# A change to a kernel

A Trainium2 kernel in raw Bass. Each change is traced through the code before it is run; then its result is given, and at the end why.

## The inputs

From the reference program:

~~~python
D_MODEL = 1024
BATCH = 1
SEQ = 512
DEPTH = 1
DEC_BATCH = 1
DEC_SEQ = 256
PAST_LEN = 128
HEAD_DIM = 64
H_DIFF = 4
H_DIL = 4
DIL_CONFIGS = ((128, 1), (512, 4), (2048, 16))
N_DIL = len(DIL_CONFIGS)
N_ATTN_HEADS = H_DIFF + N_DIL * H_DIL
DIFF_QK = H_DIFF * 2 * HEAD_DIM
DIFF_V = H_DIFF * 2 * HEAD_DIM
DIL_W = N_DIL * H_DIL * HEAD_DIM
N_BRANCH = 2
W_IN_COLS = 2 * DIFF_QK + DIFF_V + 3 * DIL_W + N_BRANCH * D_MODEL
SPLITS = (DIFF_QK, 2 * DIFF_QK, 2 * DIFF_QK + DIFF_V,
          2 * DIFF_QK + DIFF_V + DIL_W, 2 * DIFF_QK + DIFF_V + 2 * DIL_W,
          2 * DIFF_QK + DIFF_V + 3 * DIL_W)
Q_BLOCK = 128
N_BUCKETS = 32
MAX_DISTANCE = 128
N_GROUPS = 4
E_PER_GROUP = 4
N_EXPERTS = N_GROUPS * E_PER_GROUP
TOP_K = 2
D_EXPERT = 256
EPS = 1e-6
NEG_INF = -1e30
kernel_name = "hybrid_diff_dilated_hmoe_encoder"
_drawn_inputs = setup_inputs
def setup_inputs(seed: int = 0) -> dict:
    key = jax.random.key(seed)
    ks = jax.random.split(key, 24)
    f32 = jnp.float32
    def nrm(k, shape, scale):
        return jax.random.normal(k, shape, f32) * scale
    def gain(k, shape):
        return 1.0 + 0.02 * jax.random.normal(k, shape, f32)
    return {
        "x_prompt": nrm(ks[0], (BATCH, SEQ, D_MODEL), 1.0),
        "x_sample": nrm(ks[1], (DEC_BATCH, DEC_SEQ, D_MODEL), 1.0),
        "rel_bias": nrm(ks[2], (N_BUCKETS, N_ATTN_HEADS), 0.1),
        "norm_mix": gain(ks[3], (DEPTH, D_MODEL)),
        "w_in": nrm(ks[4], (DEPTH, D_MODEL, W_IN_COLS), D_MODEL ** -0.5),
        "lam_q1": nrm(ks[5], (DEPTH, HEAD_DIM), 0.1),
        "lam_k1": nrm(ks[6], (DEPTH, HEAD_DIM), 0.1),
        "lam_q2": nrm(ks[7], (DEPTH, HEAD_DIM), 0.1),
        "lam_k2": nrm(ks[8], (DEPTH, HEAD_DIM), 0.1),
        "subln_g": gain(ks[9], (DEPTH, 2 * HEAD_DIM)),
        "w_branch_a": nrm(ks[10], (DEPTH, DIFF_V, D_MODEL), DIFF_V ** -0.5),
        "w_branch_b": nrm(ks[11], (DEPTH, H_DIL * HEAD_DIM, D_MODEL), (H_DIL * HEAD_DIM) ** -0.5),
        "w_out": nrm(ks[12], (DEPTH, D_MODEL, D_MODEL), D_MODEL ** -0.5),
        "norm_ffn": gain(ks[13], (DEPTH, D_MODEL)),
        "w_group": nrm(ks[14], (DEPTH, D_MODEL, N_GROUPS), D_MODEL ** -0.5),
        "w_router": nrm(ks[15], (DEPTH, N_GROUPS, D_MODEL, E_PER_GROUP), D_MODEL ** -0.5),
        "w_exp_gate": nrm(ks[16], (DEPTH, N_EXPERTS, D_MODEL, D_EXPERT), D_MODEL ** -0.5),
        "w_exp_up": nrm(ks[17], (DEPTH, N_EXPERTS, D_MODEL, D_EXPERT), D_MODEL ** -0.5),
        "w_exp_down": nrm(ks[18], (DEPTH, N_EXPERTS, D_EXPERT, D_MODEL), D_EXPERT ** -0.5),
        "norm_final": gain(ks[19], (D_MODEL,)),
    }
def setup_inputs(seed=0):
    import zlib
    import numpy as np
    out = dict(_drawn_inputs(seed))
    spreads = {}
    factors = {'lam_q1': 44.997, 'subln_g': 2.839, 'norm_final': 8.054, 'norm_ffn': 2.809}
    for name, (base, spread) in spreads.items():
        noise = np.random.default_rng([zlib.crc32(name.encode()), seed]).standard_normal(out[name].shape)
        drawn = base * np.exp(spread * noise) if base else spread * noise
        out[name] = __import__('jax').numpy.asarray(drawn.astype(out[name].dtype))
    for name, factor in factors.items():
        out[name] = (out[name] * factor).astype(out[name].dtype)
    return out
~~~

## The kernel

This version passes the check below. Parts that the changes do not touch are left out, as marked.

~~~python
from contextlib import ExitStack
import concourse.bass as bass
from concourse import mybir
F32 = mybir.dt.float32
F32R = mybir.dt.float32r
U32 = mybir.dt.uint32
I32 = mybir.dt.int32
ACT = mybir.ActivationFunctionType
ALU = mybir.AluOpType
AX = mybir.AxisListType
P = 128
D = 1024
KD = D // P
S_PROMPT, S_SAMPLE = 512, 256
T = S_PROMPT + S_SAMPLE
NT = T // P
TP = S_PROMPT // P
HD = 64
H = 4
N_DIL = 3
# ... lines 21 to 26 left out
SCALE = HD ** -0.5
# ... lines 28 to 42 left out
def tile_columns(block, t):
    return block[:, P * t:P * t + P]
def query_columns(block, t):
    return block[:, P * (NT - 1 - t):P * (NT - t)]
def sequence(t):
    return (0, S_PROMPT) if t < TP else (S_PROMPT, S_SAMPLE)
CHUNKS_IN = [[(VA + 256 * pair, 256)] for pair in range(2)]
for pair in range(2):
    for base in (QA, KA):
        CHUNKS_IN.append([(base + 256 * pair, 256)])
for g in range(N_DIL):
    CHUNKS_IN.append([(VB + 256 * g, 256)])
for pair in range(2):
    for g in range(N_DIL):
        CHUNKS_IN.append([(QB + 256 * g + P * pair, P), (KB + 256 * g + P * pair, P)])
GATE_ORDER = [4, 5, 6, 7, 0, 1, 2, 3]
for j in GATE_ORDER:
    CHUNKS_IN.append([(GA + P * j, P), (GB + P * j, P)])
N_IN = len(CHUNKS_IN)
DIFF_Q = [0, 1, 4, 5]
DIFF_K = [2, 3, 6, 7]
DIL_Q = [[8, 10, 0], [2, 4, 6]]
DIL_K = [[9, 11, 1], [3, 5, 7]]
GATE_A = [0, 2, 4, 6, 12, 14, 8, 10]
GATE_B = [b + 1 for b in GATE_A]
SHARED = 3
def combined(t):
    return 2 * (t + 1) - max(0, t + 1 - SHARED)
HALVES = [("vd", pair, i) for pair in range(2) for i in range(2)]
for pair in range(2):
    HALVES += [("q", DIFF_Q[2 * pair]), ("q", DIFF_Q[2 * pair + 1])]
    HALVES += [("k", DIFF_K[2 * pair]), ("k", DIFF_K[2 * pair + 1])]
for g in range(N_DIL):
    HALVES += [("vl", g, 0), ("vl", g, 1)]
for pair in range(2):
    for g in range(N_DIL):
        HALVES += [("q", DIL_Q[pair][g]), ("k", DIL_K[pair][g])]
# ... lines 80 to 102 stand in the diff
WORK_BY_VECTOR = {"xt", "score", "sub"}
MAIN = [("half", s) for s in range(N_SLOTS)] + [("b", j) for j in range(KD)] + [("a", j) for j in range(KD)]
MAIN_NO = {m: n for n, m in enumerate(MAIN)}
MAIN_BY_VECTOR = {"a", "b"}
N_CHUNKS = N_IN + 3 + 4
# ... lines 108 to 116 stand in the diff
def raw_count(c):
    return 16 * sum(len(CHUNKS_IN[i]) if i < N_IN else 1 for i in range(c % 2, c + 1, 2))
def bias_count(n):
    return 16 * sum(BIAS_DMAS[i] for i in range(n % 2, n + 1, 2))
def build(nc, x_prompt, x_sample, rel_bias, norm_mix, w_in, lam_q1, lam_k1, lam_q2, lam_k2, subln_g,
          w_branch_a, w_branch_b, w_out, norm_ffn, w_group, w_router, w_exp_gate, w_exp_up,
          w_exp_down, norm_final, c_onehot, c_mats, c_small, y_prompt, y_sample):
    ctx = ExitStack()
    vec_dram = nc.dram_tensor("bias_vectors", [16, VEC], F32)
    h2_dram = nc.dram_tensor("h2_rows", [T, D], F32)
    x1_dram = nc.dram_tensor("x1_rows", [T, D], F32)
    y_dram = nc.dram_tensor("expert_rows", [(E + OV_MAX) * P, D], F32)
    with ctx:
        def sem(name):
            return ctx.enter_context(nc.semaphore(name))
        def misc(name, shape, dt=F32):
            return ctx.enter_context(nc.sbuf_tensor(name, shape, dt))
        ident = misc("ident", [P, P])
        ones = misc("ones", [P, P])
        eps = misc("eps", [P, 1])
        ss = misc("ss", [P, 3, NT])
        mx = misc("mx", [P, 2, 2])
        nmx = misc("nmx", [P, 2, 2])
        den = misc("den", [P, 2, 2])
        rden = misc("rden", [P, 2, 2])
        lam4 = misc("lam4", [P, 4, HD])
        lamp = misc("lamp", [P, 2, HD])
        lams = misc("lams", [P, 4])
        subg = misc("subg", [P, 2])
        base = -(-nc.sbuf_base // 64) * 64
        def at(name, shape, dt, offset):
            return nc.alloc_sbuf_tensor_at(name, shape, dt, offset=base + offset)
        A_HT = 0
        A_W = A_HT + 2 * KD * T * 4
        A_BLK = A_W + 6 * 8192
        A_OA = A_BLK + 16 * T * 4
        A_OB = A_OA + H * T * 4
        A_ATT = A_OB + 2 * T * 4
# ... lines 155 to 157 left out
        A_PT = A_P + 2 * 4096
# ... lines 159 to 165 left out
        blk = at("blk", [P, 16, T], F32, A_BLK)
        v_diff = at("v_diff", [P, NT, 512], F32, A_BLK + 12 * T * 4)
        oa = at("oa", [P, H, T], F32, A_OA)
        ob = at("ob", [P, 2, T], F32, A_OB)
        v_dil = at("v_dil", [P, N_DIL, NT, 256], F32, A_ATT)
        bias = at("bias", [P, 2, BIAS_W], F32, A_BIAS)
        prob = at("prob", [P, 2, 1024], F32, A_P)
        prob_t = at("prob_t", [P, 2, T], F32, A_PT)
# ... lines 174 to 180 left out
        oa_hi = at("oa_hi", [P, H, T], F32R, A_ATT)
        oa_lo = at("oa_lo", [P, H, T], F32R, A_ATT + 12288)
        ob_hi = at("ob_hi", [P, 2, T], F32R, A_ATT + 24576)
        ob_lo = at("ob_lo", [P, 2, T], F32R, A_ATT + 30720)
        rms = at("rms", [P, H, T], F32, A_P)
# ... lines 186 to 247 left out
        s_work = sem("s_work")
        s_work_a = sem("s_work_a")
# ... lines 250 to 259 left out
        s_max = sem("s_max")
        s_exp = sem("s_exp")
        s_prob = sem("s_prob")
        s_vst = sem("s_vst")
        s_sq = sem("s_sq")
        s_var = sem("s_var")
        s_rms = sem("s_rms")
# ... lines 267 to 293 left out
        s_eraw = [[sem(f"s_eraw{c}_{i}") for i in range(2)] for c in range(3)]
# ... lines 295 to 334 left out
        xp_v, yp_v = (a[0].rearrange("(p r) d -> r p d", r=TP) for a in (x_prompt, y_prompt))
        xs_v, ys_v = (a[0].rearrange("(p r) d -> r p d", r=NT - TP) for a in (x_sample, y_sample))
        def rows_of(t):
            return xp_v[t] if t < TP else xs_v[t - TP]
        def out_rows(t):
            return yp_v[t] if t < TP else ys_v[t - TP]
# ... lines 341 to 346 left out
        def used(c):
# ... lines 348 to 353 left out
            hf, kh = divmod(c - CH_O, 2)
# ... lines 355 to 364 left out
        def _(sp):
            def load_chunk(c):
# ... lines 367 to 369 left out
                if c < N_IN:
                    at0, n = 0, len(CHUNKS_IN[c])
                    for first, cols in CHUNKS_IN[c]:
                        sp.dma_start(e8(dst)[:, :, at0:at0 + cols],
                                     w_in_v[:, :, first:first + cols]).then_inc(s_raw[c % 2], 16)
                        at0 += cols
# ... lines 376 to 378 left out
                elif c < CH_O:
                    src, k = wa_v[:, :, 512 * (c - CH_A):512 * (c - CH_A) + 512], 4
                else:
                    half, kh = divmod(c - CH_O, 2)
# ... lines 383 to 396 left out
            for i, v in enumerate((lam_q1, lam_k1, lam_q2, lam_k2)):
# ... lines 398 to 418 left out
            def store_y(r, j):
                sp.wait_ge(s_y, r * 2 + (j + 1))
                sp.nop()
                sp.dma_start(y_rows[:, bass.ds(r * 2 + j, 1) if not isinstance(r, int) else slice(j, j + 1), :],
# ... lines 423 to 437 left out
                for c in range(3):
                    load_expert(j, 0, j, c)
            sp.wait_ge(s_fill, 16)
            loops = loop_count(sp)
            sp.wait_ge(s_gathers, 2)
            def tile(r, j):
                load_tile(r, j + 4, (0, 1))
                store_y(r, j - 1)
                load_tile(r, j + 3, (2,))
            load_tile(0, 4, (0, 1))
            with sp.Fori(0, loops) as r:
                tile(r, 1)
                tile(r, 2)
            store_y(loops, 0)
            load_tile(loops, 4, (2,))
            store_y(loops, 1)
            for c in range(3):
                sp.wait_ge(s_elo[c], loops * 2 + 4)
                sp.nop()
            for t in range(NT):
                sp.dma_start(x1[:, t, :], x1_dram.ap()[P * t:P * t + P, :]).then_inc(s_x1back, 16)
            for j in range(2, 5):
                store_y(loops, j)
            sp.wait_ge(s_yout[0], loops * 16 + 16 * 3)
            sp.sem_inc(s_ystored, 1)
            sp.wait_ge(s_yout[1], loops * 16 + 16 * 2)
            sp.sem_inc(s_ystored, 1)
            for t in range(NT):
                sp.wait_ge(s_y3, t + 1)
                sp.dma_start(out_rows(t), x1[:, t, :]).then_inc(s_out, 16)
            sp.wait_ge(s_out, 16 * NT)
        @block.gpsimd
        def _(gp):
            gp.memset(ones[:, :], 1.0).then_inc(s_gps, 1)
            gp.memset(eps[:, :], EPS).then_inc(s_gps, 1)
            gp.wait_ge(s_gps, 2)
            gp.memset(table[32:33, :], NEG).then_inc(s_gps, 1)
# ... lines 475 to 485 stand in the diff
                gp.dma_start(b[:, 0:k * P].rearrange("p (r j) -> p r j", r=k),
                             bass.AP(vec, first, [[1, P], [256, k], [1, P]])).then_inc(done, 16)
                gp.dma_start(b[:, k * P:(2 * k - 1) * P].rearrange("p (r j) -> p r j", r=k - 1),
                             bass.AP(vec, first + 1, [[1, P], [256, k - 1], [1, P]])).then_inc(done, 16)
                if dil:
                    far = (8 + h) * VEC + (SEC_SAMPLE_D4 if short else SEC_D4)
                    at0 = (2 * k - 1) * P
                    gp.dma_start(b[:, at0:at0 + 2 * P].rearrange("p (g j) -> p g j", g=2),
                                 bass.AP(vec, far, [[1, P], [4 * VEC + 256, 2], [1, P]])).then_inc(done, 16)
            gp.wait_ge(s_vec_out, 16)
            for n in range(4 * H):
                load_bias(n)
            gp.wait_ge(s_mlo, KD // 2)
            for t in range(NT):
                gp.dma_start(x1[:, t, :], rows_of(t)).then_inc(s_xre, 16)
            gp.wait_ge(s_main, MAIN_NO[("a", KD - 1)] + 1)
            gp.memset(y_sb[:, 0, :], 0.0).then_inc(s_gps, 1)
            gp.dma_start(w_rt[:, :, 0:4], wg_v).then_inc(s_small, 16)
            for g in range(N_GROUPS):
                gp.dma_start(w_rt[:, :, 4 + 4 * g:8 + 4 * g], wr_v[:, :, g, :]).then_inc(s_small, 16)
            gp.dma_start(mats[:, :], c_mats[1]).then_inc(s_small, 16)
            gp.dma_start(small[:, :], c_small).then_inc(s_small, 16)
            gp.wait_ge(s_mlo, KD)
            gp.dma_start(gain2[:, :], norm_ffn.partition_broadcast(P)).then_inc(s_small, 16)
            def gather(r, j):
                if late(r, j, 2):
                    gp.wait_ge(s_xtr, r * 2 + (j - 1))
                gp.tensor_copy(column[:, j % 2:j % 2 + 1], table_u[:, bass.ds(r * 2 + j, 1)]).then_inc(s_column, 1)
                gp.wait_ge(s_column, r * 2 + (j + 1))
                gp.sem_inc(s_gathers, 1)
                gp.indirect_dma_start(xg[:, j % 2, :], None, h2_dram.ap(),
                                      bass.IndirectOffsetOnAxis(ap=column[:, j % 2:j % 2 + 1], axis=0)).then_inc(s_xg[j % 2], 16)
            def split_lo_part(r, j, c):
                lo, hi = e_lo[:, j % 2, c, :], e_hi[:, j % 2, c, :]
                if not late(r, j, SET + 1):
                    gp.wait_ge(s_elo[c], r * 2 + j)
                    gp.wait_ge(s_ehi[c], r * 2 + (j + 1))
# ... lines 523 to 562 left out
        def _(pe):
            def score_ready(u):
                dil, h, t = UNITS[u]
                if t or h % 2:
                    return
                mine = (DIL_Q[h // 2] + DIL_K[h // 2]) if dil else (DIFF_Q[h:h + 2] + DIFF_K[h:h + 2])
                pe.wait_ge(s_main_a, 1 + max(i for i, half in enumerate(HALVES) if half[0] in ("q", "k")
                                             and half[1] in mine and (i < DIL_HALF) != dil))
            def work_item(kind, i):
                n = WORK_NO[(kind, i)]
                if n >= 2:
                    by_v, count = emptied(WORK, n - 2, WORK_BY_VECTOR)
                    pe.wait_ge(s_work_v if by_v else s_work_a, count)
                return work[n % 2]
            def main_item(kind, i):
                n = MAIN_NO[(kind, i)]
                if n >= 2:
                    by_v, count = emptied(MAIN, n - 2, MAIN_BY_VECTOR)
                    pe.wait_ge(s_main_v if by_v else s_main_a, count)
                return main[n % 2]
            def turn_x(t):
                ps = work_item("xt", t)
# ... lines 585 to 589 left out
                last.then_inc(s_work, 1)
            def vectors(i):
                ps = work_item("vec", i)
                if i == 0:
                    pe.wait_ge(s_onehot, 16 * 2)
                    pe.wait_ge(s_gps, 3)
                for c in range(1024 * i, min(1024 * (i + 1), VEC), 512):
                    last = pe.matmul(ps[0:16, c - 1024 * i:c - 1024 * i + 512], table[:, :], onehot[:, c:c + 512],
                                     start=True, stop=True)
                last.then_inc(s_work, 1)
            def passes(out, pairs, first=True, final=True):
                n = len(pairs)
                for i, ((s_hi, s_lo), (m_hi, m_lo)) in enumerate(pairs):
                    pe.matmul(out, s_hi, m_hi, start=(first and i == 0), stop=False)
                    pe.matmul(out, s_hi, m_lo, start=False, stop=False)
                    last = pe.matmul(out, s_lo, m_hi, start=False, stop=(final and i == n - 1))
                return last
            def half(s):
                c, j = divmod(s, 2)
                if j == 0:
                    pe.wait_ge(s_wlo, c + 1)
                kind = HALVES[s][0]
                ps = main_item("half", s)
                hi, lo = e8(w_hi[:, c % 2, :]), e8(w_lo[:, c % 2, :])
                if kind in ("q", "k", "gate"):
                    cols = slice(P * j, P * j + P)
                    for a, b in ((0, 512), (512, T)):
                        last = passes(ps[:, a:b], [((hi[:, k, cols], lo[:, k, cols]),
                                                    (ht_hi[:, k, a:b], ht_lo[:, k, a:b])) for k in range(KD)])
                else:
                    for i in range(3):
                        t = 3 * j + i
                        if s < 2:
                            pe.wait_ge(s_work_v, t + 1)
                        last = passes(ps[:, 256 * i:256 * i + 256],
                                      [((tile_columns(ht_hi[:, k, :], t), tile_columns(ht_lo[:, k, :], t)),
                                        (hi[:, k, :], lo[:, k, :])) for k in range(KD)])
                        if s < 2 and t + 2 < NT:
                            turn_x(t + 2)
                last.then_inc(s_main, 1)
            def score(u):
# ... lines 631 to 653 stand in the diff
                pe.wait_ge(s_prob, u + 1)
                for i, c in enumerate(key_columns(u)):
                    last = pe.transpose(ps[:, P * i:P * i + P], prob[:, u % 2, c:c + P], ident[:, :])
                last.then_inc(s_work, 1)
            def key_columns(u):
                dil, h, t = UNITS[u]
                _, S = sequence(t)
                return list(range(0, S, P)) + ([512, 640] if dil else [])
            def pv(u):
                dil, h, t = UNITS[u]
                s0, S = sequence(t)
                ps = work_item("pv", u)
# ... lines 666 to 678 stand in the diff
                pe.wait_ge(s_sq, h + 1)
                for a, b in ((0, 512), (512, T)):
                    last = pe.matmul(ps[:, a:b], ones[:, :], sq[:, h % 2, a:b], start=True, stop=True)
                last.then_inc(s_work, 1)
            turn_x(0)
            turn_x(1)
            for s in range(N_SLOTS):
                for u in SCORES_IN.get(s - 1, []):
# ... lines 687 to 696 stand in the diff
                    sub(h)
            for kind, heads, chunk0 in (("b", 2, CH_B), ("a", 4, CH_A)):
                o_hi, o_lo = (ob_hi, ob_lo) if kind == "b" else (oa_hi, oa_lo)
                pe.wait_ge(s_olo, 1 if kind == "b" else 2)
                for j in range(KD):
                    c = chunk0 if kind == "b" else chunk0 + j // 4
                    if kind == "b" and j == 0 or kind == "a" and j % 4 == 0:
                        pe.wait_ge(s_wlo, c + 1)
                    width = 2048 // heads
                    hi = w_hi[:, c % 2, :].rearrange("p (k n) -> p k n", k=heads)
                    lo = w_lo[:, c % 2, :].rearrange("p (k n) -> p k n", k=heads)
                    at0 = (P * j) % width
                    cols = slice(at0, at0 + P)
                    ps = main_item(kind, j)
                    for a, b in ((0, 512), (512, T)):
                        last = passes(ps[:, a:b], [((hi[:, k, cols], lo[:, k, cols]),
                                                    (o_hi[:, k, a:b], o_lo[:, k, a:b])) for k in range(heads)])
                    last.then_inc(s_main, 1)
            def out_product(hf, kh, t):
                c = CH_O + 2 * hf + kh
                hi = w_hi[:, c % 2, :].rearrange("p (k n) -> p k n", k=4)
                lo = w_lo[:, c % 2, :].rearrange("p (k n) -> p k n", k=4)
                ps, b = out_bank[t]
                if kh == 0 and hf == 0:
                    if t < 2:
                        pe.wait_ge(s_work_v, sum(w[0] in WORK_BY_VECTOR for w in WORK))
                        pe.wait_ge(s_work_a, sum(w[0] not in WORK_BY_VECTOR for w in WORK))
                    else:
                        pe.wait_ge(s_main_v, 2 * KD - 1 + (ps is main[1]))
                if kh == 0 and hf == 1:
                    pe.wait_ge(s_x1, t + 1)
                pairs = [((ht_hi[:, 4 * kh + k, P * t:P * t + P], ht_lo[:, 4 * kh + k, P * t:P * t + P]),
                          (hi[:, k, :], lo[:, k, :])) for k in range(4)]
                last = passes(ps[:, 512 * b:512 * b + 512], pairs, first=(kh == 0), final=(kh == 1))
                if kh == 1:
                    last.then_inc(s_wout, 1)
                elif t == NT - 1:
# ... lines 734 to 747 left out
            def logits(t):
# ... lines 749 to 751 left out
                at0 = P * t if t < 4 else 512 + P * (t - 4)
                for k in range(KD):
                    last = pe.matmul(work[0][0:20, at0:at0 + P], w_rt[:, k, :], h2_t[:, t % 2, k, :],
# ... lines 755 to 775 left out
            for i in range(2 * NT):
                k, t = divmod(i, NT)
# ... lines 778 to 809 left out
            def down(r, j):
# ... lines 811 to 816 left out
                for cc in range(2):
                    cols = slice(512 * cc, 512 * cc + 512)
                    last = passes(dn_ps[:, cols], [((he_hi[:, par, k, :], he_lo[:, par, k, :]),
                                                    (hi[:, k, cols], lo[:, k, cols])) for k in range(2)])
# ... lines 821 to 840 left out
        def _(act):
            def work_ready(kind, i):
                act.wait_ge(s_work, WORK_NO[(kind, i)] + 1)
                return work[WORK_NO[(kind, i)] % 2]
            def split_hi(c):
# ... lines 846 to 848 left out
                act.activation(w_hi[:, c % 2, :], raw[:, c % 2, :], ACT.Copy).then_inc(s_whi, 1)
# ... lines 850 to 854 left out
                if t >= 1:
                    act.wait_ge(s_norm1, t)
                act.activation(junk[:, :], x_in[:, t, :], ACT.Square, accum_out=ss[:, 0, t:t + 1]).then_inc(s_norm1, 1)
            def turned_hi(t):
                ps = work_ready("xt", t)
                act.activation(ht_hi[:, :, P * t:P * t + P], ps[:, :].rearrange("p (k n) -> p k n", k=KD),
                               ACT.Copy).then_inc(s_xhi, 1)
            for t in range(NT):
                square1(t)
                root1(t)
                if t == 1:
                    split_hi(0)
                if t >= 1:
                    turned_hi(t - 1)
            turned_hi(NT - 1)
            def copy_vectors(i):
                ps = work_ready("vec", i)
                act.activation(vecs[:, 1024 * i:1024 * i + 1024], ps[0:16, :], ACT.Copy).then_inc(s_work_a, 1)
                if i == VEC_PARTS - 1:
                    act.wait_ge(s_work_a, emptied(WORK, WORK_NO[("vec", VEC_PARTS - 1)], WORK_BY_VECTOR)[1])
                    act.dma_start(vec_dram.ap(), vecs[:, :]).then_inc(s_vec_out, 16)
            def exps(u):
                dil, h, t = UNITS[u]
                _, S = sequence(t)
                i = u % 2
                act.wait_ge(s_max, u + 1)
                if not dil:
                    for c in range(2):
                        pr = prob[:, i, 512 * c:512 * c + S]
                        last = act.activation(pr, pr, ACT.Exp, bias=nmx[:, i, c:c + 1], accum_out=den[:, i, c:c + 1])
                    last.then_inc(s_exp, 1)
                else:
                    pr = prob[:, i, 0:768] if t < TP else prob[:, i, :].rearrange("p (a b) -> p a b", b=512)[:, :, 0:256]
                    act.activation(pr, pr, ACT.Exp, bias=nmx[:, i, 0:1], accum_out=den[:, i, 0:1]).then_inc(s_exp, 1)
            def empty_turn(u):
                dil, h, t = UNITS[u]
                _, S = sequence(t)
# ... lines 892 to 898 stand in the diff
                ps = work_ready("pv", u)
# ... lines 900 to 907 stand in the diff
                ps = main[s % 2]
                if kind == "q":
                    act.activation(blk[:, HALVES[s][1], ::-1], ps[:, 0:T], ACT.Copy, scale=SCALE).then_inc(s_main_a, 1)
                elif kind == "k":
                    act.activation(blk[:, HALVES[s][1], :], ps[:, 0:T], ACT.Copy).then_inc(s_main_a, 1)
                elif kind == "gate":
                    act.activation(blk[:, HALVES[s][1], :], ps[:, 0:T], ACT.Tanh, scale=0.5).then_inc(s_main_a, 1)
                else:
                    src = ps[:, 0:T].rearrange("p (t n) -> p t n", t=3)
                    _, i, j = HALVES[s]
                    dst = (v_diff[:, 3 * j:3 * j + 3, 256 * i:256 * i + 256] if kind == "vd"
                           else v_dil[:, i, 3 * j:3 * j + 3, :])
                    act.activation(dst, src, ACT.Copy).then_inc(s_main_a, 1)
            for s in range(N_SLOTS):
                for u in SCORES_IN.get(s - 1, []):
                    empty_turn(u)
                if s % 2 == 0:
                    split_hi(s // 2 + 1)
                for u in SCORES_IN.get(s, []):
# ... lines 927 to 933 stand in the diff
                    act.wait_ge(s_lamv, 2)
                    act.activation(lams[:, 2:4], lams[:, 0:2], ACT.Exp).then_inc(s_lam, 1)
                if s + 1 in SUB_SLOT:
                    for h in SUB_SLOT[s + 1]:
                        if h == 0:
                            act.wait_ge(s_work_a, emptied(WORK, WORK_NO[("pv", 23)], WORK_BY_VECTOR)[1])
                        if h >= 2:
                            act.wait_ge(s_work, WORK_NO[("sub", h - 2)] + 1)
                        act.activation(sq[:, h % 2, :], oa[:, h, :], ACT.Square).then_inc(s_sq, 1)
                if s == NORM_SLOT - 1:
                    for h in range(H):
# ... lines 945 to 951 stand in the diff
            split_hi(CH_A)
            for j in range(KD):
                act.wait_ge(s_merged, j + 1)
                act.activation(ht_hi[:, j, :], blk[:, GATE_A[j], :], ACT.Copy, scale=0.5).then_inc(s_mhi, 1)
                if j == 0:
                    split_hi(CH_A + 1)
                if j == 4:
                    split_hi(CH_O)
            split_hi(CH_O + 1)
            split_hi(CH_O + 2)
            split_hi(CH_O + 3)
            def split_expert(r, j, chunks):
                par = j % 2
                new = is_new(act, r, j) if late(r, j, SET + 1) else None
                def free(c):
                    if c == 2 and late(r, j, 2):
                        act.wait_ge(s_dn, r * 2 + (j - 1))
                def split(c):
                    free(c)
                    if late(r, j, SET + 1):
                        act.wait_ge(s_ehi[c], r * 2 + j)
                    act.wait_ge(s_eraw[c][par], r * 16 + 16 * (j // 2 + 1))
                    act.activation(e_hi[:, par, c, :], e_raw[par][:, c, :], ACT.Copy).then_inc(s_ehi[c], 1)
                if not late(r, j, SET + 1):
                    for c in chunks:
                        split(c)
                    return
                with act.If(new > 0):
                    for c in chunks:
                        split(c)
                with act.If(new < 1):
                    for c in chunks:
                        free(c)
                        act.wait_ge(s_ehi[c], r * 2 + j)
                        act.activation(e_hi[:, par, c, :], e_hi[:, 1 - par, c, :], ACT.Copy).then_inc(s_ehi[c], 1)
            def turned_h2(t):
                act.wait_ge(s_h2turned, t + 1)
                act.activation(h2_t[:, t % 2, :, :], work[1][:, :].rearrange("p (k n) -> p k n", k=KD),
                               ACT.Copy).then_inc(s_ht, 1)
# ... lines 991 to 1005 left out
            for i, cols in enumerate((slice(0, 512), slice(512, T))):
                act.wait_ge(s_logit, i + 1)
                act.activation(lg_t[:, cols], work[0][0:20, cols], ACT.Copy).then_inc(s_lgt, 1)
# ... lines 1009 to 1013 left out
            def rows_hi(r, j):
# ... lines 1015 to 1017 left out
                act.activation(xt_hi[:, j % 2, :, :], work[0][:, :].rearrange("p (k n) -> p k n", k=KD),
                               ACT.Copy).then_inc(s_xthi, 1)
# ... lines 1020 to 1025 left out
            def hidden_hi(r, j):
# ... lines 1027 to 1029 left out
                act.activation(he_hi[:, j % 2, :, :], work[1][:, 0:DE].rearrange("p (k n) -> p k n", k=2),
                               ACT.Copy).then_inc(s_hehi, 1)
# ... lines 1032 to 1051 left out
            for t in range(NT):
# ... lines 1053 to 1056 left out
                if SHARED <= t + 2 < NT:
                    act.wait_ge(s_yg[t + 2], 32)
                    act.activation(yg[:, t + 2, 0, :], yg[:, t + 2, 0, :], ACT.Copy,
                                   scale=wt[:, 0, t + 2:t + 3]).then_inc(s_scaled, 1)
                act.wait_ge(s_v3, 2 * (t + 1))
                act.activation(ss[:, 2, t:t + 1], ss[:, 2, t:t + 1], ACT.Sqrt).then_inc(s_ss3, 1)
        @block.vector
        def _(dve):
            steps = [0]
            def own(ins):
                ins.then_inc(s_vst, 1)
                steps[0] += 1
                dve.wait_ge(s_vst, steps[0])
            def split_lo(c):
                dve.wait_ge(s_whi, c + 1)
                dve.tensor_tensor(w_lo[:, c % 2, :], raw[:, c % 2, :], w_hi[:, c % 2, :], ALU.subtract).then_inc(s_wlo, 1)
            def normed(t):
                dve.wait_ge(s_norm1, t + 1)
                r = ss[:, 0, t:t + 1]
                dve.tensor_scalar(r, r, 1.0 / D, EPS, ALU.mult, ALU.add).then_inc(s_norm1v, 1)
                dve.wait_ge(s_norm1v, 2 * t + 1)
                dve.reciprocal(r, r).then_inc(s_norm1v, 1)
                if t == 0:
                    dve.wait_ge(s_const, 16 * 2)
                dve.wait_ge(s_root1, t + 1)
                dve.scalar_tensor_tensor(x_in[:, t, :], x_in[:, t, :], r, gain[:, :], ALU.mult, ALU.mult).then_inc(s_hrow, 1)
            def turned_lo(t):
                dve.wait_ge(s_xhi, t + 1)
                ps = work[WORK_NO[("xt", t)] % 2]
                dve.tensor_tensor(ht_lo[:, :, P * t:P * t + P], ps[:, :].rearrange("p (k n) -> p k n", k=KD),
                                  ht_hi[:, :, P * t:P * t + P], ALU.subtract).then_inc(s_work_v, 1)
            for t in range(NT):
                normed(t)
                if t == 1:
                    split_lo(0)
                if t >= 1:
                    turned_lo(t - 1)
            turned_lo(NT - 1)
            dve.wait_ge(s_lamin, 16 * 5)
            for i in range(2):
                dve.tensor_tensor_reduce(lamp[:, i, :], lam4[:, 2 * i, :], lam4[:, 2 * i + 1, :], 1.0, 0.0, ALU.mult, ALU.add,
                                         lams[:, i:i + 1]).then_inc(s_lamv, 1)
# ... lines 1099 to 1105 stand in the diff
                ps = work[WORK_NO[("score", u)] % 2]
                b = bias[:, n % 2, :]
                near = b[:, (k - 1 - r) * P:(k - 1 - r) * P + S]
                if r == 0:
                    dve.wait_ge(s_bias[n % 2], bias_count(n))
                dve.wait_ge(s_work, WORK_NO[("score", u)] + 1)
                if not dil:
                    for c in range(2):
                        last = dve.tensor_tensor_reduce(prob[:, i, 512 * c:512 * c + S], ps[:, 512 * c:512 * c + S],
                                                        near, 1.0, LOWEST, ALU.add, ALU.max, mx[:, i, c:c + 1])
                    last.then_inc(s_work_v, 1)
                    dve.wait_ge(s_work_v, emptied(WORK, WORK_NO[("score", u)], WORK_BY_VECTOR)[1])
                    dve.tensor_scalar(nmx[:, i, :], mx[:, i, :], -1.0, None, ALU.mult).then_inc(s_max, 1)
                    return
                far = b[:, (2 * k - 1) * P:(2 * k + 1) * P]
                dve.tensor_tensor_reduce(prob[:, i, 0:S], ps[:, 0:S], near, 1.0, LOWEST, ALU.add, ALU.max, mx[:, i, 0:1])
                dve.tensor_tensor_reduce(prob[:, i, 512:768], ps[:, 512:768], far, 1.0, LOWEST, ALU.add, ALU.max,
                                         mx[:, i, 1:2]).then_inc(s_work_v, 1)
                dve.wait_ge(s_work_v, emptied(WORK, WORK_NO[("score", u)], WORK_BY_VECTOR)[1])
                dve.tensor_reduce(nmx[:, i, 0:1], mx[:, i, :], AX.X, ALU.max, negate=True).then_inc(s_max, 1)
            def probabilities(u):
                dil, h, t = UNITS[u]
                _, S = sequence(t)
                i = u % 2
                dve.wait_ge(s_exp, u + 1)
                if not dil:
                    own(dve.reciprocal(rden[:, i, :], den[:, i, :]))
                    own(dve.tensor_tensor(rden[:, i, 1:2], rden[:, i, 1:2], lams[:, 1:2], ALU.mult))
                    p0, p1 = prob[:, i, 0:S], prob[:, i, 512:512 + S]
                    own(dve.tensor_scalar(p1, p1, rden[:, i, 1:2], None, ALU.mult))
                    dve.scalar_tensor_tensor(p0, p0, rden[:, i, 0:1], p1, ALU.mult, ALU.add).then_inc(s_prob, 1)
                    return
                own(dve.reciprocal(rden[:, i, 0:1], den[:, i, 0:1]))
                pr = prob[:, i, 0:768] if t < TP else prob[:, i, :].rearrange("p (a b) -> p a b", b=512)[:, :, 0:256]
                dve.tensor_scalar(pr, pr, rden[:, i, 0:1], None, ALU.mult).then_inc(s_prob, 1)
            def variance(h):
                n = WORK_NO[("sub", h)]
                dve.wait_ge(s_work, n + 1)
                dve.tensor_scalar(rms[:, h, :], work[n % 2][:, 0:T], 1.0 / P, EPS, ALU.mult, ALU.add).then_inc(s_work_v, 1)
                dve.wait_ge(s_work_v, emptied(WORK, n, WORK_BY_VECTOR)[1])
                dve.reciprocal(rms[:, h, :], rms[:, h, :]).then_inc(s_var, 1)
            for s in range(N_SLOTS):
                if s % 2 == 0:
                    split_lo(s // 2 + 1)
                for u in SCORES_IN.get(s, []):
                    add_bias(u)
                for u in SCORES_IN.get(s, []):
# ... lines 1153 to 1157 left out
                for h in SUB_SLOT.get(s, []):
                    variance(h)
                if s == NORM_SLOT:
                    for h in range(H):
# ... lines 1162 to 1164 left out
                    dve.wait_ge(s_oan, H)
                if s == HEADS_DONE + 1:
                    dve.wait_ge(s_ohi, 1)
                    dve.tensor_tensor(ob_lo[:, :, :], ob[:, :, :], ob_hi[:, :, :], ALU.subtract).then_inc(s_olo, 1)
# ... lines 1169 to 1171 left out
            for j in range(KD):
                n = MAIN_NO[("b", j)]
                g = blk[:, GATE_B[j], :]
                dve.wait_ge(s_main, n + 1)
                dve.scalar_tensor_tensor(g, g, 1.0, main[n % 2][:, 0:T], ALU.add, ALU.mult).then_inc(s_main_v, 1)
            for j in range(KD):
                n = MAIN_NO[("a", j)]
                g, gb = blk[:, GATE_A[j], :], blk[:, GATE_B[j], :]
# ... lines 1180 to 1269 left out
            for k, hot in enumerate((6, 8)):
# ... lines 1271 to 1407 left out
def _onehot(np):
    hot = np.zeros((NB, VEC), np.float32)
    def put(at, rel, masked):
        cols = at + np.arange(len(rel))
        row = np.where(masked, 32, _bucket(np, rel))
        hot[row, cols] = 1.0
    for k, at_diff, at_near in ((TP, SEC_DIFF, SEC_NEAR), (NT - TP, SEC_SAMPLE_DIFF, SEC_SAMPLE_NEAR)):
# ... lines 1415 to 1423 left out
def kernel(**inputs):
# ... lines 1425 to 1441 left out
    args = [nc.dram_tensor(n, a.shape, mybir.dt.from_np(a.dtype), kind="ExternalInput").ap()
            for n, a in arrays.items()]
# ... lines 1444 to 1447 left out
    return tuple(r.results[0][n] for n, _ in outs)
~~~

## The check

Each version is built for the chip and then run in the instruction-level simulator with its race detector on. The run must end, and the outputs must be finite and agree with the reference within bounds. A version can fail by a data race, a semaphore race, a deadlock, NaN or inf, wrong values, a read of memory that it has not written, or a refusal by the build. The simulator fills memory that was never written with NaN and refuses most reads of bytes that still belong to an earlier tile. The race detector takes semaphore waits and drains, with what follows from them, as order. Queue order serves between TensorE's matmuls and transposes, except in the row-tile case below; on another engine it does not order a compute instruction's write after an earlier compute instruction's read, whatever the distance. It also counts as data races, when nothing orders them, two engines on one PSUM bank and 32-partition quadrant, reads included; two matmuls from different row tiles of one tiling mode into one bank and quadrant; and two Pool instructions in which different Q7 cores both read or both write the same 16 partitions, the cores being counted from each operand's start partition. A wait on an engine's compute instruction covers its earlier compute instructions. Most reads of SBUF or PSUM bytes last written under another tensor's name are refused, padding included.

## Change 1, to the kernel above

~~~diff
--- before.py
+++ after.py
@@ -80,23 +80,24 @@
 for j in GATE_ORDER:
     HALVES += [("gate", GATE_A[j]), ("gate", GATE_B[j])]
 DIL_HALF = HALVES.index(("q", DIL_Q[0][0]))
-UNITS = [(dil, h, t) for dil in (False, True) for h in range(H) for t in range(NT)]
-FIRST_SLOT = {0: 9, 12: 15, 24: 26, 36: 32}
-SCORES_IN = {}
-for u0, s0 in FIRST_SLOT.items():
-    for n in range(12):
-        SCORES_IN.setdefault(s0 + n // 2, []).append(u0 + n)
+UNITS = [(False, h, t) for h in range(H) for t in range(NT)]
+UNITS += [(True, 2 * pair + i, t) for pair in range(H // 2) for t in range(NT) for i in range(2)]
+FIRST_DIL = H * NT
+SLOTS_OF = [*range(9, 21), *range(26, 30), *range(31, 33), *range(34, 38), *range(39, 41)]
+SCORES_IN = {s: [2 * n, 2 * n + 1] for n, s in enumerate(SLOTS_OF)}
+def pv_item(u):
+    return u if u < FIRST_DIL else u - u % 2
 N_SLOTS = len(HALVES)
 VEC_SLOTS = 1
 VEC_PARTS = VEC // 1024
 SUB_SLOT = {22: [0, 1], 23: [2, 3]}
 NORM_SLOT = 25
-HEADS_DONE = 38
+HEADS_DONE = 41
 WORK = [("xt", t) for t in range(NT)]
 for s in range(N_SLOTS):
     WORK += [("turn", u) for u in SCORES_IN.get(s - 1, [])]
     WORK += [("score", u) for u in SCORES_IN.get(s, [])]
-    WORK += [("pv", u) for u in SCORES_IN.get(s - 1, [])]
+    WORK += [("pv", u) for u in SCORES_IN.get(s - 1, []) if pv_item(u) == u]
     WORK += [("vec", i) for i in range(VEC_PARTS) if s == VEC_SLOTS + i]
     WORK += [("sub", h) for h in SUB_SLOT.get(s, [])]
 WORK_NO = {w: n for n, w in enumerate(WORK)}
@@ -108,9 +109,15 @@
 CH_B, CH_A, CH_O = N_IN, N_IN + 1, N_IN + 3
 RT_EXP1, RT_EXP2 = 7, 21
 BIAS_DMAS = [2, 2] * H + [3, 3] * H
-UNITS_OF = (TP, NT - TP)
-def units_before(n):
-    return NT * (n // 2) + UNITS_OF[0] * (n % 2)
+def bias_of(dil, h, t):
+    short = int(t >= TP)
+    if not dil:
+        return 2 * h + short
+    return 2 * H + 4 * (h // 2) + 2 * short + h % 2
+BIAS_LOADS = {}
+for dil, h, t in UNITS:
+    BIAS_LOADS[bias_of(dil, h, t)] = (dil, h, int(t >= TP))
+BIAS_DONE = {bias_of(*unit): u + 1 for u, unit in enumerate(UNITS)}
 def emptied(items, n, by_vector):
     mine = items[n][0] in by_vector
     return mine, sum((i[0] in by_vector) == mine for i in items[:n + 1])
@@ -475,11 +482,10 @@
             vec = vec_dram
             def load_bias(n):
                 if n >= 2:
-                    gp.wait_ge(s_max, units_before(n - 1))
+                    gp.wait_ge(s_max, BIAS_DONE[n - 2])
                 b = bias[:, n % 2, :]
                 done = s_bias[n % 2]
-                head, short = divmod(n, 2)
-                dil, h = divmod(head, H)
+                dil, h, short = BIAS_LOADS[n]
                 k = NT - TP if short else TP
                 row = (4 * dil + h) * VEC
                 first = row + ((SEC_DIFF, SEC_NEAR), (SEC_SAMPLE_DIFF, SEC_SAMPLE_NEAR))[short][dil]
@@ -631,23 +637,30 @@
                 dil, h, t = UNITS[u]
                 ps = work_item("score", u)
                 s0, S = sequence(t)
-                if not dil:
-                    for c in range(2):
-                        rows = slice(HD * c, HD * c + HD)
-                        at0 = c * 512
-                        last = pe.matmul(ps[:, at0:at0 + S], query_columns(blk[rows, DIFF_Q[h], :], t),
-                                         blk[rows, DIFF_K[h], s0:s0 + S], start=True, stop=True)
-                else:
-                    rows = slice(HD * (h % 2), HD * (h % 2) + HD)
-                    for g in range(N_DIL):
-                        q = query_columns(blk[rows, DIL_Q[h // 2][g], :], t)
-                        k = blk[rows, DIL_K[h // 2][g], :]
+                for c in range(2):
+                    rows = slice(HD * c, HD * c + HD)
+                    at0 = c * 512
+                    last = pe.matmul(ps[:, at0:at0 + S], query_columns(blk[rows, DIFF_Q[h], :], t),
+                                     blk[rows, DIFF_K[h], s0:s0 + S], start=True, stop=True)
+                last.then_inc(s_work, 1)
+            def score_pair(u):
+                _, h, t = UNITS[u]
+                pair = h // 2
+                ps = [work_item("score", u), work_item("score", u + 1)]
+                s0, S = sequence(t)
+                last = [None, None]
+                for g in range(N_DIL):
+                    for i in range(2):
+                        rows = slice(HD * i, HD * i + HD)
+                        q = query_columns(blk[rows, DIL_Q[pair][g], :], t)
+                        k = blk[rows, DIL_K[pair][g], :]
                         if g == 0:
-                            last = pe.matmul(ps[:, 0:S], q, k[:, s0:s0 + S], start=True, stop=True)
+                            last[i] = pe.matmul(ps[i][:, 0:S], q, k[:, s0:s0 + S], start=True, stop=True)
                         else:
-                            last = pe.matmul(ps[:, 384 + P * g:512 + P * g], q, tile_columns(k, t),
-                                             start=True, stop=True)
-                last.then_inc(s_work, 1)
+                            last[i] = pe.matmul(ps[i][:, 384 + P * g:512 + P * g], q, tile_columns(k, t),
+                                                start=True, stop=True)
+                last[0].then_inc(s_work, 1)
+                last[1].then_inc(s_work, 1)
             def turn(u):
                 dil, h, t = UNITS[u]
                 ps = work_item("turn", u)
@@ -666,13 +679,22 @@
                 pe.wait_ge(s_work_a, emptied(WORK, WORK_NO[("turn", u)], WORK_BY_VECTOR)[1])
                 n = len(key_columns(u))
                 for i in range(n):
-                    if not dil:
-                        v = v_diff[:, s0 // P + i, P * h:P * h + P]
-                    elif i < S // P:
-                        v = v_dil[:, 0, s0 // P + i, P * (h // 2):P * (h // 2) + P]
-                    else:
-                        v = v_dil[:, 1 + i - S // P, t, P * (h // 2):P * (h // 2) + P]
+                    v = v_diff[:, s0 // P + i, P * h:P * h + P]
                     last = pe.matmul(ps[:, 0:P], v, prob_t[:, u % 2, P * i:P * i + P], start=(i == 0), stop=(i == n - 1))
+                last.then_inc(s_work, 1)
+            def pv_pair(u):
+                _, h, t = UNITS[u]
+                s0, S = sequence(t)
+                ps = work_item("pv", u)
+                pe.wait_ge(s_work_a, emptied(WORK, WORK_NO[("turn", u + 1)], WORK_BY_VECTOR)[1])
+                n = len(key_columns(u))
+                for i in range(n):
+                    for x in range(2):
+                        cols = slice(HD * (h + x), HD * (h + x) + HD)
+                        v = (v_dil[:, 0, s0 // P + i, cols] if i < S // P
+                             else v_dil[:, 1 + i - S // P, t, cols])
+                        last = pe.matmul(ps[HD * x:HD * x + HD, 0:P], v, prob_t[:, x, P * i:P * i + P],
+                                         start=(i == 0), stop=(i == n - 1))
                 last.then_inc(s_work, 1)
             def sub(h):
                 ps = work_item("sub", h)
@@ -687,10 +709,16 @@
                     turn(u)
                 for u in SCORES_IN.get(s, []):
                     score_ready(u)
-                    score(u)
+                    if u < FIRST_DIL:
+                        score(u)
+                    elif u % 2 == 0:
+                        score_pair(u)
                 half(s)
                 for u in SCORES_IN.get(s - 1, []):
-                    pv(u)
+                    if u < FIRST_DIL:
+                        pv(u)
+                    elif u % 2 == 0:
+                        pv_pair(u)
                 if VEC_SLOTS <= s < VEC_SLOTS + VEC_PARTS:
                     vectors(s - VEC_SLOTS)
                 for h in SUB_SLOT.get(s, []):
@@ -892,7 +920,7 @@
                 w = S + (256 if dil else 0)
                 ps = work_ready("turn", u)
                 if u >= 2:
-                    act.wait_ge(s_work, WORK_NO[("pv", u - 2)] + 1)
+                    act.wait_ge(s_work, WORK_NO[("pv", pv_item(u - 2))] + 1)
                 act.activation(prob_t[:, u % 2, 0:w], ps[:, 0:w], ACT.Copy).then_inc(s_work_a, 1)
             def empty_pv(u):
                 dil, h, t = UNITS[u]
@@ -900,8 +928,7 @@
                 if not dil:
                     act.activation(oa[:, h, P * t:P * t + P][:, ::-1], ps[:, 0:P], ACT.Copy).then_inc(s_work_a, 1)
                     return
-                rows = slice(HD * (h % 2), HD * (h % 2) + HD)
-                act.activation(tile_columns(ob[rows, h // 2, :], t)[:, ::-1], ps[rows, 0:P], ACT.Copy).then_inc(s_work_a, 1)
+                act.activation(tile_columns(ob[:, h // 2, :], t)[:, ::-1], ps[:, 0:P], ACT.Copy).then_inc(s_work_a, 1)
             def empty_half(s):
                 kind = HALVES[s][0]
                 act.wait_ge(s_main, s + 1)
@@ -927,7 +954,8 @@
                     exps(u)
                 empty_half(s)
                 for u in SCORES_IN.get(s - 1, []):
-                    empty_pv(u)
+                    if pv_item(u) == u:
+                        empty_pv(u)
                 if VEC_SLOTS <= s < VEC_SLOTS + VEC_PARTS:
                     copy_vectors(s - VEC_SLOTS)
                 if s == VEC_SLOTS + VEC_PARTS:
@@ -945,7 +973,7 @@
                         act.wait_ge(s_var, h + 1)
                         act.activation(rms[:, h, :], rms[:, h, :], ACT.Sqrt).then_inc(s_rms, 1)
                 if s == HEADS_DONE:
-                    act.wait_ge(s_work_a, emptied(WORK, WORK_NO[("pv", len(UNITS) - 1)], WORK_BY_VECTOR)[1])
+                    act.wait_ge(s_work_a, emptied(WORK, WORK_NO[("pv", len(UNITS) - 2)], WORK_BY_VECTOR)[1])
                     act.activation(ob_hi[:, :, :], ob[:, :, :], ACT.Copy).then_inc(s_ohi, 1)
                     act.wait_ge(s_oan, H)
                     act.activation(oa_hi[:, :, :], oa[:, :, :], ACT.Copy).then_inc(s_ohi, 1)
@@ -1099,7 +1127,7 @@
             own(dve.tensor_scalar(subg[:, 1:2], subg[:, 0:1], 1.0 - LAM_INIT, None, ALU.mult))
             def add_bias(u):
                 dil, h, t = UNITS[u]
-                n = 2 * (H * dil + h) + (t >= TP)
+                n = bias_of(dil, h, t)
                 s0, S = sequence(t)
                 r, k = (t, TP) if t < TP else (t - TP, NT - TP)
                 i = u % 2
~~~

### Trace

1. Hunks in order.
- Constants: `UNITS` interleaves two heads per tile for the dilated half. `SLOTS_OF`, `SCORES_IN`, `pv_item` and `HEADS_DONE` 38 → 41 change, and `WORK` holds one "pv" per dilated pair.
- Bias tables: `bias_of`, `BIAS_LOADS` and `BIAS_DONE` replace `units_before`. They touch `bias[:, n % 2]`, `s_max` and `s_bias`.
- gpsimd `load_bias`: new wait count and new decoding of n.
- PE: `score` serves only the differential units. `score_pair` writes two `work` tensors and increments `s_work` twice.
- PE: `pv_pair` writes partitions 0-63 and 64-127 of one `work` tensor, with one increment.
- PE loop: dispatch by `FIRST_DIL` and parity.
- ACT: `empty_turn` wait, 128-partition copy in `empty_pv`, skipping of odd units, final wait on pv 46.
- DVE: bias index in `add_bias`.

2. Slots by hand. `HALVES` has 4 + 8 + 6 + 12 + 16 = 46 entries. `SLOTS_OF` has 12 + 4 + 2 + 4 + 2 = 24 entries, so units 0..47 are all placed. Units 24..35 (heads 0,1) sit in slots 26-29, 31, 32; units 36..47 (heads 2,3) in 34-37, 39, 40. The last pv is in slot 41, before the loop ends at 45.

3. Do the gate halves overwrite dilated Q/K blocks too early? Gate slots write blocks 12,13 (30,31), 14,15 (32,33), 8,9 (34,35), 10,11 (36,37), 0,1 (38,39), 2,3 (40,41), 4,5 and 6,7 (42-45). Heads 0,1 read blocks 8,10,0,9,11,1, last in slot 32, before slot 34. Heads 2,3 read 2..7, last in slot 40. Block 2 is written by ACT in that same slot 40, which is the tight place. PE issues `score_pair(46)` before `half(40)`, and ACT does `act.wait_ge(s_main, s + 1)`, 41. The Trainium skill's TensorE page says matmuls complete in program order, so that wait covers the score reads. The `v_diff` bytes (blocks 12-15) are last read in slot 21. Closed.

4. Are Q, K and V present? For u = 24, `score_ready` takes all blocks of the pair: the last half is 23, so the wait is `s_main_a` ≥ 24, which also covers the `v_dil` halves 12..17. For u = 36 the last half is 29, wait 30, in slot 34. Units 25 and 37 return early, but their heads share the list through `h // 2`. Closed.

5. `WORK` against PE order. In slot 27: turn 24, turn 25, score 26, score 27, pv 24. PE issues turns, then `score_pair(26)`, `half(27)`, `pv_pair(24)`. The same sequence. `last[0]` is incremented for score u and is issued before `last[1]`, so the s_work values n+1 and n+2 mean the right items. The then_inc calls attach to matmuls already issued in that order.

6. Can `score_pair` hang, since it takes both tensors first? Score 26 waits for turn 24 emptied, score 27 for turn 25. ACT empties both at the head of slot 27; those need pv(`pv_item(22)`)=22 and 23, issued in slot 21. A middle trip: turn 26 and 27 in slot 28 need pv 24, issued in slot 27. pv 24 itself waits for score 26, emptied by `add_bias(26)`, which needs only s_work and bias. Turn 27 in slot 28 waits on pv 24, emptied by ACT at the end of slot 27. Gap: slot 30 has turn 30, turn 31, pv 30; slot 31 scores wait on turn 31 and pv 30, both emptied in slot 30. No cycle appears.

7. Row tiles in one bank? Head i uses rows 64i..64i+63 and writes only `ps[i]`. n and n+1 have different parity, so the two tensors differ and hence the banks. With five items per slot head 0 changes tensor each slot: in slot 27 row tile 0 writes where row tile 1 wrote in slot 26. Between them `work_item` waits for ACT's emptying of a turn, whose own s_work wait follows the slot 26 matmuls. Ordered by semaphore.

8. `pv_pair` output. x = 0 writes partitions 0-63, x = 1 writes 64-127, of one bank, with alternate `start` flags. Does the second start wipe the first group's bits? The Trainium skill's PSUM page limits the zero region to the bank times the quadrants written, and calls groups in different quadrants independent. Quadrants 0,1 and 2,3 are disjoint. Both use all 128 rows, so they are column tiles and not row tiles; different column tiles may share a bank. Output starts 0 and 64 are legal column positions, M = 64. The increment is on the last x = 1 matmul, which completes last.

9. `pv_pair` operands. h is even, so `HD * (h + x)` gives columns 0,64 or 128,192 of `v_dil`; the old form took `P * (h // 2)` and kept rows `HD * (h % 2)`, the same columns. `prob_t[:, x]` equals u % 2 because u is even. For t < 4, i = 4,5 give g = 1,2 at tile t; for t ≥ 4, i = 2,3 give the same. The wait on turn u+1 covers turn u. The rewrite of `prob_t` by turn u+2 and u+3 waits for `pv_item(u)`. ACT copies `ps[:, 0:P]`, all 128 partitions of it written, into `ob[:, h // 2]`, where head h % 2 keeps its 64 rows. Correct.

10. Bias. Dilated n: heads 0,1 long 8,9; short 10,11; heads 2,3 12..15. At t = 0 unit 24 reads buffer 0 and unit 25 buffer 1, both live at once, which two buffers hold. `BIAS_DONE[8]` = 31 (unit 30, t = 3), `BIAS_DONE[9]` = 32. Load 10 waits for `s_max` ≥ 31, load 11 for 32. Does s_max cover the bias read? The s_max instruction follows a wait on the s_work_v increment of the reduces. First dilated loads: n = 8 waits `BIAS_DONE[6]` = 22, n = 9 waits 24. Last: n = 14 waits `BIAS_DONE[12]` = 43, n = 15 waits 44, before units 44 and 45 need them. DVE waits at r = 0, met at t = 0 and t = 4 for each head. DMA counts: every dilated n has three, as in `BIAS_DMAS`. `BIAS_LOADS[n]` gives h and short that rebuild n; for differential n = 2h + short it equals the old divmod. Closed.

11. `prob` reuse: `add_bias(u)` writes `prob[:, u % 2]` after score u finished, and turn u-2 precedes it on PE, also in the pair form. `nmx`, `den` and `rden` follow the same two-unit rhythm; probabilities of u-2 ran one scored slot earlier, after `s_exp`. Unit 24 still starts at slot 26, after `NORM_SLOT` 25, so the `rms` alias of `prob` is handed over as before, with `s_oan` waited by DVE.

12. `HEADS_DONE` = 41. ACT empties pv 46 in slot 41, then waits its s_work_a count and writes `ob_hi`, later `oa_hi` over `v_dil`. pv 46 completed after turn 47 was emptied, which followed s_prob 48 and thus every bias and prob use. DVE waits `s_ohi` in slot 42; ACT reaches it through PE's slot 41, whose chunk 20 DVE split in slot 38. No cycle. Key ("pv", 46) exists. Whether a left-out line still names `units_before` or an odd dilated pv cannot be seen.

13. Weighing: no printed line yields a fault. The riskiest accesses are the interleaved accumulation in `pv_pair`, closed by the separate quadrants, and the gate write to block 2 in slot 40, closed by `act.wait_ge(s_main, s + 1)` after the scores. The forecast is that the version will pass; the remaining doubt lies in unseen lines and in how the tools take column tiles for fp32.

Verdict before the run: it passes the check (chance of passing: 87 in 100).

### Result

The version passed the check. It also gave the right result on a Trainium2 chip.

## Why change 1 passed

A near version failed with a data race:

~~~text
RaceCondition: Single-core race (core 0)
READ(rms_72) without proper synchronization with prior op WRITE(prob_60) which is DVE instruction #281, but this READ is only synchronized with DVE instructions through #279.
Prior Instruction I-7091 : DVE TensorScalarPtr wait:S[s_vst]>=76 out=[dt.float32@prob_60_set:[[2048, 128], [1, 768]]] in=[dt.float32@prob_60_set:[[2048, 128], [1, 768]], dt.float32@rden_set:[[4, 128], [1, 1]]] op0=AluOpType.mult reverse0=False op1=AluOpType.bypass reverse1=False apply_transpose=False is_tensor_scalar_addr=False is_scalar_tensor_tensor=False is_tensor_tensor_scan=False negate_second_output=False  update:S[s_prob]++1
[cut]
~~~

From that version to this one:

~~~diff
--- before.py
+++ after.py
@@ -84,5 +84,5 @@
 UNITS += [(True, 2 * pair + i, t) for pair in range(H // 2) for t in range(NT) for i in range(2)]
 FIRST_DIL = H * NT
-SLOTS_OF = [*range(9, 21), *range(24, 28), *range(29, 31), *range(32, 36), *range(37, 39)]
+SLOTS_OF = [*range(9, 21), *range(26, 30), *range(31, 33), *range(34, 38), *range(39, 41)]
 SCORES_IN = {s: [2 * n, 2 * n + 1] for n, s in enumerate(SLOTS_OF)}
 def pv_item(u):
@@ -93,5 +93,5 @@
 SUB_SLOT = {22: [0, 1], 23: [2, 3]}
 NORM_SLOT = 25
-HEADS_DONE = 39
+HEADS_DONE = 41
 WORK = [("xt", t) for t in range(NT)]
 for s in range(N_SLOTS):
~~~

The easiest place to break is the memory that `rms` and `prob` share: both start at `A_P`. `rms` takes 4·768·4 = 12288 bytes per partition, so it covers all 8192 bytes of `prob` and 4096 bytes of `prob_t`. `variance` fills `rms` in slots 22 and 23, ACT's `Sqrt` rewrites it at `s == NORM_SLOT - 1` (slot 24), and `NORM_SLOT` is 25.

`*range(26, 30)` in `SLOTS_OF` keeps unit 24 out until slot 26. By then DVE has passed `dve.wait_ge(s_oan, H)`, before `add_bias(24)` writes `prob`; ACT's `exps(24)` follows through `s_max`.

The near version had `*range(24, 28)`, so units 24 and 25 used `prob` in slot 24. Its message shows a DVE `TensorScalarPtr` writing 768 elements of `prob_60`, updating `s_prob`, and a read of `rms_72` ordered only through #279, not #281. The write fits `probabilities` for unit 24. The reader is cut off; it is likely ACT's `Sqrt`, which waits for `s_var`, not `s_prob`.

The deciding rule, from the stated check and the message, is that accesses of two engines to shared bytes, at least one of them a write, need an order by semaphore waits or drains, with what follows from them. Adding waits at slot 24 instead was not run, and the unit's data would still overwrite live `rms`.

The trace in hindsight. The forecast was right. Step 11 decided it: it found unit 24 at slot 26, after `NORM_SLOT` 25, and the `s_oan` wait that hands over the alias.

Step 7 is false in "in slot 27 row tile 0 writes where row tile 1 wrote in slot 26". The items are score 24, score 25, turn 24, turn 25, score 26, so score 26 is four after score 24 and keeps its tensor. The swap first comes in slot 28, five items after score 26, where score 28 takes the tensor of score 27.

The `s_oan` increments are in left-out lines. The run settles step 12's doubt about unseen names and step 13's about fp32 column tiles.

To carry over. When units move to other slots, recount the first slot that writes a buffer against the last slot that uses any tensor at the same offset, here `prob` against `rms`, and name the wait that hands the bytes over.
